# A change to a kernel

A Trainium2 kernel in raw Bass. Each change is traced through the code before it is run; then its result is given, and at the end why.

## The inputs

From the reference program:

~~~python
D_MODEL = 1024
BATCH = 1
SEQ = 512
DEPTH = 2
HEAD_DIM = 64
Q_BLOCK = 128
ROPE_THETA = 10000.0
NORM_EPS = 1e-6
A_HEADS = 4
A_V_DIM = 2 * HEAD_DIM
B_HEADS = 8
B_PATTERNS = ((128, 1), (512, 4), (2048, 16))
C_HEADS = 4
C_NOPE_DIM = 64
C_ROPE_DIM = 32
C_V_DIM = 128
C_Q_RANK = 384
C_KV_RANK = 256
D_HEADS = 4
D_HEAD_DIM = 128
MIX_WIDTH = A_HEADS * A_V_DIM + B_HEADS * HEAD_DIM
EVEN_WIDTHS = (A_HEADS * 2 * HEAD_DIM, A_HEADS * 2 * HEAD_DIM, A_HEADS * A_V_DIM,
               B_HEADS * HEAD_DIM, B_HEADS * HEAD_DIM, B_HEADS * HEAD_DIM)
ODD_WIDTHS = (C_Q_RANK, C_KV_RANK, C_ROPE_DIM,
              D_HEADS * D_HEAD_DIM, D_HEADS * D_HEAD_DIM, D_HEADS * D_HEAD_DIM)
EVEN_IN = 3072
ODD_IN = 2208
D_FF = 2816
CONV_WIDTH = 3
N_EVEN = (DEPTH + 1) // 2
N_ODD = DEPTH // 2
kernel_name = "hybrid_diff_dilated_mla_stickbreak_trunk"
_drawn_inputs = setup_inputs
def setup_inputs(seed: int = 0) -> dict:
    key = jax.random.key(seed)
    ks = iter(jax.random.split(key, 32))
    def dense(shape, fan_in):
        return jax.random.normal(next(ks), shape, jnp.float32) * (fan_in ** -0.5)
    def gain(shape):
        return 1.0 + 0.02 * jax.random.normal(next(ks), shape, jnp.float32)
    def small(shape, std):
        return std * jax.random.normal(next(ks), shape, jnp.float32)
    return {
        "x": jax.random.normal(next(ks), (BATCH, SEQ, D_MODEL), jnp.float32),
        "mix_norm_g": gain((DEPTH, D_MODEL)),
        "ffn_norm_g": gain((DEPTH, D_MODEL)),
        "final_norm_g": gain((D_MODEL,)),
        "ab_w_in": dense((N_EVEN, D_MODEL, EVEN_IN), D_MODEL),
        "a_lambda_q1": small((N_EVEN, HEAD_DIM), 0.1),
        "a_lambda_k1": small((N_EVEN, HEAD_DIM), 0.1),
        "a_lambda_q2": small((N_EVEN, HEAD_DIM), 0.1),
        "a_lambda_k2": small((N_EVEN, HEAD_DIM), 0.1),
        "a_subln_g": gain((N_EVEN, A_V_DIM)),
        "ab_w_out": dense((N_EVEN, MIX_WIDTH, D_MODEL), MIX_WIDTH),
        "cd_w_in": dense((N_ODD, D_MODEL, ODD_IN), D_MODEL),
        "c_q_norm_g": gain((N_ODD, C_Q_RANK)),
        "c_w_uq": dense((N_ODD, C_Q_RANK, C_HEADS * (C_NOPE_DIM + C_ROPE_DIM)), C_Q_RANK),
        "c_kv_norm_g": gain((N_ODD, C_KV_RANK)),
        "c_w_ukv": dense((N_ODD, C_KV_RANK, C_HEADS * (C_NOPE_DIM + C_V_DIM)), C_KV_RANK),
        "cd_w_out": dense((N_ODD, MIX_WIDTH, D_MODEL), MIX_WIDTH),
        "ffn_w_up": dense((DEPTH, D_MODEL, 2 * D_FF), D_MODEL),
        "ffn_conv_w": dense((DEPTH, CONV_WIDTH, D_FF), CONV_WIDTH),
        "ffn_conv_b": small((DEPTH, D_FF), 0.01),
        "ffn_w_down": dense((DEPTH, D_FF, D_MODEL), D_FF),
    }
def setup_inputs(seed=0):
    import zlib
    import numpy as np
    out = dict(_drawn_inputs(seed))
    spreads = {}
    factors = {'ffn_norm_g': 2.963,
     'final_norm_g': 2.995,
     'a_lambda_q1': 8.0,
     'a_subln_g': 4.072,
     'c_q_norm_g': 8.0,
     'c_kv_norm_g': 8.0,
     'ffn_conv_b': 8.0}
    for name, (base, spread) in spreads.items():
        noise = np.random.default_rng([zlib.crc32(name.encode()), seed]).standard_normal(out[name].shape)
        drawn = base * np.exp(spread * noise) if base else spread * noise
        out[name] = __import__('jax').numpy.asarray(drawn.astype(out[name].dtype))
    for name, factor in factors.items():
        out[name] = (out[name] * factor).astype(out[name].dtype)
    return out
~~~

## The kernel

This version passes the check below. Parts that the changes do not touch are left out, as marked.

~~~python
import math
from contextlib import ExitStack
import concourse.bass as bass
from concourse import mybir
SEQ, DM, DFF = 512, 1024, 2816
NT = SEQ // 128
KT = DM // 128
FT = DFF // 128
UNIT = 2048
LO_COLS = 512
IN_COLS = 4 * 384
EPS = 1e-6
# ... lines 13 to 30 left out
def trunk_program(nc, x_in, weights, consts, masks, vectors, gains, out):
    f32, f32r, bf16 = mybir.dt.float32, mybir.dt.float32r, mybir.dt.bfloat16
    ACT, ALU, AX = mybir.ActivationFunctionType, mybir.AluOpType, mybir.AxisListType
    ds = bass.ds
    n_tiles = W_ALL
    with ExitStack() as ctx:
# ... lines 37 to 41 left out
        hT_hi = sb("hT_hi", [128, KT, SEQ], f32r)
        hT_lo = sb("hT_lo", [128, KT, SEQ], f32r)
# ... lines 44 to 78 left out
        sub_gain = sb("sub_gain", [128, 128])
# ... lines 80 to 84 left out
        rstd = sb("rstd", [128, 16])
# ... lines 86 to 114 left out
        src_ready = sem("src_ready")
        turned, turn_hi, turn_lo = sem("turned"), sem("turn_hi"), sem("turn_lo")
# ... lines 117 to 135 left out
        class Own:
# ... lines 137 to 146 left out
            def loop(self, i, turns, marks):
                start, self.shift = self.n, i * marks
                def end():
                    assert self.n - start == marks, self.n - start
                    self.n, self.shift = start + turns * marks, 0
# ... lines 152 to 169 left out
        def latents_ending(n):
            return [(kind, t) for kind, t, parts in D_FILL.get(n, ()) if 1 in parts]
# ... lines 172 to 174 left out
        def c_fill(what):
            kind, t = what
            return (t, t, 0, 384) if kind == "q" else (4 + t, t, 384, 672)
# ... lines 178 to 183 left out
        def _(sp):
# ... lines 185 to 198 left out
            with sp.Fori(1, n_tiles // 2) as j:
                for slot in range(2):
                    sp.wait_ge(w_lo_ready, 2 * j + slot - 1)
                    sp.dma_start(w_raw[:, slot, :].unsqueeze(1),
                                 weights[ds(2 * j + slot, 1), :, :].rearrange("m p n -> p m n"))\
# ... lines 204 to 207 left out
            for t in range(NT):
                sp.wait_ge(front_scaled, t + 1)
                sp.wait_ge(src_ready, 5 * NT + t + 1)
# ... lines 211 to 213 left out
        def _(pool):
# ... lines 215 to 235 left out
            def rope_tile(g, t):
                pool.wait_ge(part_sum, 4 * g + (t + 1))
                src = y[:, t, ds(384 * g, 256)].rearrange("p (m d) -> p m d", m=4)
                t1, t2 = (tmp[:, j, 256 * (t % 2):256 * (t % 2) + 256].rearrange("p (m d) -> p m d", m=4) for j in range(2))
                cos, sin = (tab[:, t, :].unsqueeze(1).broadcast_to([128, 4, 64]) for tab in (cos64, sin64))
# ... lines 241 to 245 left out
                k1, k2 = (tt[:, 2:4, :].unsqueeze(2).broadcast_to([128, 2, 2, 64]) for tt in (t1, t2))
# ... lines 247 to 270 left out
            kr4 = kr.unsqueeze(2)
            t1 = c_tmp[:, 0, 0:128].rearrange("p (t d) -> p t d", t=NT).unsqueeze(2)
            t2 = c_tmp[:, 1, 0:128].rearrange("p (t d) -> p t d", t=NT).unsqueeze(2)
            c4, s4 = cos32.unsqueeze(2), sin32.unsqueeze(2)
# ... lines 275 to 280 left out
            for t in range(NT):
# ... lines 282 to 284 left out
                c4, s4 = (tab[:, t, :].unsqueeze(1).broadcast_to([128, 4, 32]) for tab in (cos32, sin32))
# ... lines 286 to 292 left out
        def _(sc):
# ... lines 294 to 333 left out
            turns = [0]
            def turn_tile(t):
                for g in range(2):
                    b = 2 * t + g
                    sc.wait_ge(turned, 8 * turns[0] + b + 1)
                    sc.activation(hT_hi[:, 4 * g:4 * g + 4, t * 128:(t + 1) * 128],
                                  ps[:, b, :].rearrange("p (j n) -> p j n", j=4), ACT.Copy).then_inc(turn_hi, 1)
            def turn():
                for t in range(NT):
                    turn_tile(t)
                turns[0] += 1
            def norm(k, n):
# ... lines 346 to 360 left out
                turn_tile(3)
                turns[0] += 1
            def half_high(count, bank, place, t):
                sc.wait_ge(half_turned, count)
                sc.activation(hT_hi[:, place:place + 4, t * 128:(t + 1) * 128],
                              ps[:, bank, :].rearrange("p (j n) -> p j n", j=4), ACT.Copy).then_inc(half_hi, 1)
            def late_half(l):
                n0, place = (W_OUT1, 0) if l else (W_OUT0, 4)
                for t in range(NT):
                    if t == 3:
                        sc.wait_ge(mm_done, 4 * (n0 + 2))
                        split_hi((n0 + 1) % 2, (n0 + 1) // 2 + 2)
                    half_high(8 * l + 5 + t, t, place, t)
            def head_highs(g):
                for m in range(2):
                    rows = slice(64 * m, 64 * m + 64)
                    sc.wait_ge(qk_turned, 3 * g + 2 * m + 1)
                    sc.activation(q_split[rows, m, :], ps[rows, 2, :], ACT.Copy, scale=0.125).then_inc(head_high, 1)
                    sc.wait_ge(qk_turned, 3 * g + 2 + m)
                    sc.activation(k_high[:, m, :], ps[:, m, :], ACT.Copy).then_inc(head_high, 1)
            def copy_low(g, u, bank):
                sc.wait_ge(mm_done, 8 * g + (u + 1))
                sc.activation(y[:, u, ds(384 * g, 384)], ps[:, bank, 0:384], ACT.Copy).then_inc(part_low, 1)
            def exp_unit(kind, g, k):
                i, m, w = unit(k)
                sc.wait_ge(max_ready, 8 * g + k + 1)
                if k >= 2:
                    sc.wait_ge(pT_ready, 8 * g + k - 1)
                if kind == "B":
                    sc.activation(probs[:, m, 0:w], ps[:, m, 0:w], ACT.Exp, bias=neg_max[:, k:k + 1])\
                      .then_inc(exp_ready, 1)
                else:
                    sc.activation(probs[:, m, 0:w], ps[:, m, 0:w], ACT.Exp, bias=neg_max[:, k:k + 1],
                                  accum_out=den[:, k:k + 1]).then_inc(exp_ready, 1)
            def copy_turned(g, k):
                i, m, w = unit(k)
                sc.wait_ge(pT_ready, 8 * g + k + 1)
                if k >= 2:
                    sc.wait_ge(pv_ready, 8 * g + k - 1)
                sc.activation(probsT[:, m, 0:w], ps[:, 2 + m, 0:w], ACT.Copy).then_inc(pT_copied, 1)
            def attention_ab(kind, g, more):
                for k in range(9):
                    if k == 0 and more:
# ... lines 404 to 409 stand in the diff
                        copy_low(g + 1, 2, 4)
# ... lines 411 to 417 stand in the diff
                        split_after(W_OUT0)
                    if k == 7 and more == "last":
                        half_high(1, 4, 0, 0)
                        half_high(2, 5, 0, 1)
                if more == "last":
                    half_high(3, 4, 0, 2)
                    half_high(4, 5, 0, 3)
                elif more:
                    copy_low(g + 2, 0, 4)
                if more:
                    head_highs(g + 1)
                    sc.wait_ge(mm_done, 8 * g + 16)
                    split_hi(1, g + 3, UNIT if more == "last" else IN_COLS)
            def attention_c(h, g):
                for s in range(2):
                    sc.wait_ge(qk_turned, 24 + 4 * (g - 8) + 2 * s + 1)
                    sc.activation(qk[0:96, s, :], ps[0:96, 4 + 2 * s, :], ACT.Copy, scale=96 ** -0.5)\
                      .then_inc(qT_ready, 1)
                for k in range(9):
                    if k < 8:
                        exp_unit("C", g, k)
                    if EARLY_FILL[g].get(k - 1) == 3:
                        split_after(W_OUT1)
                    if k >= 1:
                        copy_turned(g, k - 1)
            def mlp(l, n0):
                n1 = n0 + FT
                def pair(i, before_last_split=None):
                    for s in range(2):
                        sc.wait_ge(mm_done, 8 * i + 4 * n0 + 2 * s + 2)
                        col = V_CONV + l * FT * 4 + 4 * s
                        sc.activation(qk[:, s, :], ps[:, s, :], ACT.Identity,
                                      scale=vec[:, ds(8 * i + (col + 2), 1)],
                                      bias=vec[:, ds(8 * i + (col + 3), 1)]).then_inc(conv_started[l], 1)
                    split_after_in_loop(i, n0)
                    for s in range(2):
                        sc.wait_ge(conv_done[l], 2 * i + s + 1)
                        sc.activation(qk[:, 2 + s, :], qk[:, s, :], ACT.Silu).then_inc(silu_ready[l], 1)
                    if before_last_split:
                        before_last_split()
                    split_after_in_loop(i, n0 + 1)
                    sc.wait_ge(silu_ready[l], 2 * i + 2)
                def first_highs():
# ... lines 461 to 467 left out
                def halves(u0, kt, slot, count=4):
                    sc.activation(hT_hi[:, 4 * slot + u0:4 * slot + u0 + count, :], act[:, ds(kt, count), :], ACT.Copy)\
# ... lines 470 to 504 left out
            turns[0] += 1
# ... lines 506 to 511 left out
            copy_low(1, 0, 3)
            sc.wait_ge(lam_dots, 1)
            sc.activation(lam_s[:, 2:4], lam_s[:, 0:2], ACT.Exp).then_inc(lam_exps, 1)
            with sc.Fori(0, 4) as g:
                attention_ab("A", g, "loop")
            for g, more in ((4, "first"), (5, "next"), (6, "last"), (7, "")):
                attention_ab("B", g, more)
# ... lines 519 to 610 left out
            for t in range(NT):
# ... lines 612 to 620 left out
                sc.activation(final[:, t, 0:512], final[:, t, 0:512], ACT.Copy, scale=rstd[:, t:t + 1])\
                  .then_inc(front_scaled, 1)
        @block.vector
        def _(ve):
# ... lines 625 to 627 left out
            turns = [0]
# ... lines 629 to 635 left out
            def rsqrt(a, b):
                ve.wait_ge(sd_ready, roots[0])
                cols = slice(a, b)
                own.link(ve.reciprocal(rstd[:, cols], sd[:, cols]))
                own.link(ve.tensor_tensor(rs_a[:, cols], rstd[:, cols], rstd[:, cols], ALU.mult))
                own.link(ve.scalar_tensor_tensor(rs_a[:, cols], rs_a[:, cols], -0.5, var[:, cols], ALU.mult, ALU.mult))
                own.link(ve.scalar_tensor_tensor(rstd[:, cols], rs_a[:, cols], 1.5, rstd[:, cols], ALU.add, ALU.mult))
            def refine(a, b):
                ve.wait_ge(sd_ready, roots[0])
                cols = slice(a, b)
                own.link(ve.tensor_tensor(rs_a[:, cols], sd[:, cols], sd[:, cols], ALU.mult))
                own.link(ve.scalar_tensor_tensor(rs_a[:, cols], rs_a[:, cols], -0.5, var[:, cols], ALU.mult, ALU.mult))
                own.link(ve.scalar_tensor_tensor(rstd[:, cols], rs_a[:, cols], 1.5, sd[:, cols], ALU.add, ALU.mult))
# ... lines 649 to 652 left out
            def lows(b):
                t, g = b // 2, b % 2
                ve.wait_ge(turn_hi, 8 * turns[0] + b + 1)
                hi = hT_hi[:, 4 * g:4 * g + 4, t * 128:(t + 1) * 128]
                ve.tensor_tensor(hT_lo[:, 4 * g:4 * g + 4, t * 128:(t + 1) * 128],
                                 ps[:, b, :].rearrange("p (j n) -> p j n", j=4), hi.bitcast(f32),
                                 ALU.subtract).then_inc(turn_lo, 1)
# ... lines 660 to 666 left out
            def scale_x(k, t, dst):
                if dst is xn and t >= 2:
                    ve.wait_ge(turned, 8 * turns[0] + 2 * (t - 1))
                ve.scalar_tensor_tensor(xn[:, t % 2, :] if dst is xn else dst[:, t, :], x[:, t, :],
                                        rstd[:, t:t + 1], gain[:, :], ALU.mult, ALU.mult).then_inc(src_ready, 1)
# ... lines 672 to 674 left out
            def norm(k, n):
# ... lines 676 to 700 left out
                turns[0] += 1
# ... lines 702 to 713 left out
            def add_part(g, u):
                ve.wait_ge(mm_done, 8 * g + (u + 1))
                ve.wait_ge(part_low, 4 * (g - 1) + (u - 3))
                dst = y[:, u - 4, ds(384 * g, 384)]
                ve.tensor_tensor(dst, dst, ps[:, 4 + u % 2, 0:384], ALU.add).then_inc(part_sum, 1)
# ... lines 719 to 722 left out
                                 ps[:, bank, :].rearrange("p (j n) -> p j n", j=4), hi.bitcast(f32),
                                 ALU.subtract).then_inc(half_lo, 1)
            def add_early(n0, f, bank=None):
                c, t = f // 4, f % 4
                ve.wait_ge(mm_done, 4 * n0 + f + 1)
                xs = x[:, t, 512 * c:512 * c + 512]
                ve.tensor_tensor(xs, xs, ps[:, bank or 4 + f % 2, :], ALU.add).then_inc(early_added, 1)
            def late_half(l):
                for t in range(NT):
                    if t == 3:
                        add_early(W_OUT1 if l else W_OUT0, 7)
                    half_low(8 * l + 5 + t, t, 0 if l else 4, t)
            def max_unit(g, k):
                i, m, w = unit(k)
                ve.wait_ge(scores_ready, 8 * g + k + 1)
                ve.tensor_reduce(neg_max[:, k:k + 1], ps[:, m, 0:w], AX.X, ALU.max, negate=True).then_inc(max_ready, 1)
            def weigh_unit(g, k):
                i, m, w = unit(k)
                ve.wait_ge(exp_ready, 8 * g + k + 1)
                ve.scalar_tensor_tensor(probs[:, m, 0:w], probs[:, m, 0:w], 1.0, cmul[:, 512 - w:512],
                                        ALU.mult, ALU.mult, accum_out=den[:, k:k + 1]).then_inc(mult_ready, 1)
            def heads_out(kind, h, g, i):
                bank = ps[:, 6 + i % 2, :]
                ve.wait_ge(pv_ready, 8 * g + 2 * i + 2)
                own.link(ve.reciprocal(rden[:, 2 * i:2 * i + 2], den[:, 2 * i:2 * i + 2]))
                if kind == "A":
                    own.link(ve.tensor_scalar(o_tmp[:, :], bank[:, 128:256], rden[:, 2 * i + 1:2 * i + 2], neg_lam[:, :],
                                              ALU.mult, ALU.mult))
                    o = y[:, i, ds(384 * h, 128)]
                    own.link(ve.scalar_tensor_tensor(o, bank[:, 0:128], rden[:, 2 * i:2 * i + 1],
                                                     o_tmp[:, :], ALU.mult, ALU.add))
                    ve.scalar_tensor_tensor(o_tmp[:, :], o, 1.0, o, ALU.mult, ALU.mult,
                                            accum_out=ss[:, ds(h + 4 * i, 1)]).then_inc(o_ready, 1)
                    ve.wait_ge(o_ready, 4 * g + (i + 1))
                elif kind == "B":
                    ve.tensor_tensor(y[:, i, ds(384 * g, 128)].rearrange("p (m d) -> p m d", m=2),
                                     bank[:, 0:128].rearrange("p (m d) -> p m d", m=2),
                                     rden[:, 2 * i:2 * i + 2].unsqueeze(2).broadcast_to([128, 2, 64]),
                                     ALU.mult).then_inc(o_ready, 1)
                else:
                    ve.tensor_tensor(o_C[:, i, h * 256:(h + 1) * 256].rearrange("p (m d) -> p m d", m=2),
                                     bank[:, 0:256].rearrange("p (m d) -> p m d", m=2),
                                     rden[:, 2 * i:2 * i + 2].unsqueeze(2).broadcast_to([128, 2, 128]),
# ... lines 766 to 779 stand in the diff
                    if kind == "B" and k < 8:
                        weigh_unit(g, k)
                    if k == 1:
                        split_lo(2 * g + 3, 1, IN_COLS if more else UNIT)
                    if k == 5 and more:
                        split_lo(2 * g + 4, 0, UNIT if more == "last" else IN_COLS)
                    if k in between:
                        between[k]()
                if more == "last":
                    half_low(3, 4, 0, 2)
# ... lines 790 to 795 stand in the diff
                    ve.wait_ge(qk_turned, 24 + 4 * (g - 8) + 2 * s + 2)
                    ve.tensor_copy(qk[0:96, 2 + s, :], ps[0:96, 5 + 2 * s, :]).then_inc(kT_ready, 1)
                    if s == 0:
                        add_early(W_OUT1, 4 * (g - 8), 2)
                for k in range(11):
                    if k < 8:
                        max_unit(g, k)
                    if k >= 4 and k % 2 == 0:
                        heads_out("C", h, g, (k - 4) // 2)
                    f = EARLY_FILL[g].get(k)
                    if f is not None:
                        add_early(W_OUT1, f)
            def late_first(n, t):
                ve.wait_ge(mm_done, 4 * n + (1, 2, 3, 6)[t])
                part = x[:, t, 0:512]
                ve.tensor_tensor(part, part, ps[:, t, :], ALU.add)
            def mlp(l, n0):
                ve.sem_inc(val_bank_free[l], 2)
                n1 = n0 + FT
                def pair(i, before_values=None):
                    for s in range(2):
                        col = V_CONV + l * FT * 4 + 4 * s
                        ve.wait_ge(conv_started[l], 2 * i + s + 1)
                        own.link(ve.scalar_tensor_tensor(qk[:, s, 1:SEQ], ps[:, s, 0:SEQ - 1],
                                                         vec[:, ds(8 * i + (col + 1), 1)], qk[:, s, 1:SEQ],
                                                         ALU.mult, ALU.add))
                        ve.scalar_tensor_tensor(qk[:, s, 2:SEQ], ps[:, s, 0:SEQ - 2], vec[:, ds(8 * i + col, 1)],
                                                qk[:, s, 2:SEQ], ALU.mult, ALU.add).then_inc(conv_done[l], 1)
                    if before_values:
                        before_values()
                    for s in range(2):
                        ve.wait_ge(silu_ready[l], 2 * i + s + 1)
                        ve.wait_ge(mm_done, 8 * i + 4 * (n0 + 1) + 2 * s + 2)
                        ve.tensor_tensor(act[:, ds(2 * i + s, 1), :], ps[:, 2 + s:3 + s, :], qk[:, 2 + s:3 + s, :],
                                         ALU.mult).then_inc(val_bank_free[l], 1)
                def first_lows():
                    for u in (0, 2):
                        ve.wait_ge(act_hi[l], u + 2)
                        ve.tensor_tensor(first_lo[:, u:u + 2, :], act[:, u:u + 2, :], first_hi[:, u:u + 2, :].bitcast(f32),
                                         ALU.subtract).then_inc(act_lo[l], 2)
                with ve.Fori(0, FT // 2 - 1) as i:
                    end = own.loop(i, FT // 2 - 1, 2)
                    pair(i)
                    end()
                pair(FT // 2 - 1, first_lows)
                def lows_of(done, u0, kt, slot, count=4):
                    ve.wait_ge(act_hi[l], done)
                    places = slice(4 * slot + u0, 4 * slot + u0 + count)
                    ve.tensor_tensor(hT_lo[:, places, :], act[:, ds(kt, count), :], hT_hi[:, places, :].bitcast(f32),
# ... lines 845 to 870 left out
            scale_x(0, 1, xn)
            tile_lows(1)
            tile_variance(0, 2)
            rsqrt(2, 3)
            scale_x(0, 2, xn)
            tile_variance(0, 3)
            rsqrt(3, 4)
            scale_x(0, 3, xn)
            copy_whole(0)
            tile_lows(2)
            tile_lows(3)
            turns[0] += 1
            copy_whole(1)
            ve.wait_ge(ident_loaded, 16)
            own.mark(ve.tensor_copy(ident_bf[:, :], ident))
            ve.wait_ge(cst_loaded, 16)
            ve.wait_ge(mask_loaded, 16)
            ve.tensor_copy(mask_bf[:, :], masks_f32).then_inc(masks_ready, 1)
            ve.wait_ge(vec_loaded, 16)
            for j in range(2):
                a = V_LAM + 128 * j
                own.link(ve.tensor_tensor(o_tmp[:, 64 * j:64 * j + 64], vec[:, a:a + 64], vec[:, a + 64:a + 128], ALU.mult))
            ve.tensor_reduce(lam_s[:, 0:2], o_tmp[:, :].rearrange("p (a n) -> p a n", a=2), AX.X, ALU.add)\
              .then_inc(lam_dots, 1)
            own.mark(ve.tensor_scalar(sub_gain[:, :], vec[:, V_SUB:V_SUB + 128], 1.0 - LAM_INIT, None, ALU.mult))
            def rope(t):
                copy_whole(t)
                ve.wait_ge(turned, 8)
                ve.wait_ge(part_sum, t + 1)
                src = y[:, t, 0:256].rearrange("p (m d) -> p m d", m=4)
                t1, t2 = (xn[:, t - 2, 256 * j:256 * j + 256].rearrange("p (m d) -> p m d", m=4) for j in range(2))
                cos, sin = (tab[:, t, :].unsqueeze(1).broadcast_to([128, 4, 64]) for tab in (cos64, sin64))
                own.mark(ve.tensor_tensor(t1, src, cos, ALU.mult))
                own.mark(ve.tensor_tensor(t2[:, :, 0:32], src[:, :, 32:64], sin[:, :, 0:32], ALU.mult))
                own.link(ve.tensor_tensor(t2[:, :, 32:64], src[:, :, 0:32], sin[:, :, 32:64], ALU.mult))
                ve.tensor_tensor(stage_q(t), t1[:, 0:2, :], t2[:, 0:2, :], ALU.add).then_inc(rope_ready, 1)
                k1, k2 = (tt[:, 2:4, :].unsqueeze(2).broadcast_to([128, 2, 2, 64]) for tt in (t1, t2))
                ve.tensor_tensor(stage_k(t), k1, k2, ALU.add).then_inc(rope_ready, 1)
            rope(2)
            rope(3)
            split_lo(2, 0, IN_COLS)
            head_lows(0)
            ve.wait_ge(lam_exps, 1)
# ... lines 914 to 932 stand in the diff
            norm(1, W_OUT0 + 2)
            mlp(0, W_UP0)
            norm(2, W_DQK - 2)
            def d_key(h):
                ve.wait_ge(mm_done, 4 * ((W_DQK, W_DQK + 1, W_D23, W_D23 + 1)[h]) + 4)
                ve.tensor_copy(dk[:, h, :], ps[:, (1, 3, 5, 5)[h], :]).then_inc(d_k, 1)
            for h in range(2):
                d_key(h)
            for t in range(NT):
                ve.wait_ge(mm_done, 4 * (W_DV + 1) + t + 1)
                ve.tensor_copy(dv[:, t, :], ps[:, 4 + t, :]).then_inc(dv_copied, 1)
            def copy_latent(what):
                j, t, a, b = c_fill(what)
                ve.wait_ge(latent_sum, j + 1)
                ve.tensor_copy(c_tok[:, t, a:b], ps[:, 4 + j % 2, 0:b - a]).then_inc(c_copied, 1)
            def copy_turned(n):
                p, i, m, w = d_unit(n)
                ve.wait_ge(d_turned, n + 1)
                if n >= 2:
                    ve.wait_ge(d_pv, n - 1)
                ve.tensor_copy(probsT[:, m, 0:w], ps[:, 2 + m, 0:w]).then_inc(d_copied, 1)
            def copy_out(n):
                p, i, m, w = d_unit(n)
                ve.wait_ge(d_pv, n + 2)
                ve.tensor_copy(o_D[:, i, 256 * p:256 * p + 256], ps[:, 6 + n // 2 % 2, 0:256]).then_inc(d_out, 1)
            def turned_low(c):
                ve.wait_ge(c_hi, c + 1)
                ve.scalar_tensor_tensor(hT_lo[:, c, :], ps[:, C_BANK[c], :], vec[:, V_CG + c:V_CG + c + 1],
                                        hT_hi[:, c, :].bitcast(f32), ALU.mult, ALU.subtract).then_inc(c_lo, 1)
            for n in range(16):
                p, i, m, w = d_unit(n)
                ve.wait_ge(d_soft, n + 1)
                sp_ = d_sums[:, m, 0:w]
                ve.scalar_tensor_tensor(sp_, ps[:, m, 0:w], 0.0, tmp[:, m, 0:w], ALU.max, ALU.add).then_inc(d_sp, 1)
                ve.wait_ge(d_sp, n + 1)
                own.link(ve.tensor_tensor_scan(sp_[:, ::-1], sp_[:, ::-1], sp_[:, ::-1], 0.0, ALU.add, ALU.max))
                ve.tensor_tensor(sp_, ps[:, m, 0:w], sp_, ALU.subtract).then_inc(d_arg, 1)
                if n in (4, 7):
                    d_key(2 + n // 7)
                for what in latents_ending(n):
                    copy_latent(what)
                if n >= 2:
                    copy_turned(n - 2)
# ... lines 976 to 980 left out
                if n == 14:
                    refine(0, 4)
# ... lines 983 to 993 left out
            for t in range(NT):
                ve.wait_ge(mm_done, 4 * (W_C + 2) + 2 * t + 2)
                ve.tensor_scalar(q_tok[:, t, :], ps[:, UQ_BANK[t], 0:384], rstd[:, t:t + 1], None, ALU.mult)\
                  .then_inc(q_scaled, 1)
                if t == 0:
                    refine(4, 8)
            for t in range(NT):
                ve.wait_ge(mm_done, 4 * W_UKV + t + 1)
                kv = ps[:, UKV_BANK[t]:UKV_BANK[t] + 2, 0:384].rearrange("p c (h d) -> p c h d", h=2)
                ve.tensor_scalar(k_tok[:, t, :].rearrange("p (c h d) -> p c h d", c=2, h=2)[:, :, :, 0:64],
                                 kv[:, :, :, 0:64], rstd[:, 4 + t:5 + t], None, ALU.mult)
                ve.tensor_scalar(v_tok[:, t, :].rearrange("p (c h d) -> p c h d", c=2, h=2),
                                 kv[:, :, :, 64:192], rstd[:, 4 + t:5 + t], None, ALU.mult).then_inc(kv_scaled, 1)
# ... lines 1007 to 1019 left out
            def scale_back(t):
                ve.scalar_tensor_tensor(final[:, t, 512:1024], x[:, t, 512:1024], rstd[:, t:t + 1], gain[:, 512:1024],
                                        ALU.mult, ALU.mult).then_inc(src_ready, 1)
            for t in range(NT):
# ... lines 1024 to 1032 left out
                own.link(ve.reciprocal(rstd[:, at], sd[:, at]))
                own.link(ve.tensor_tensor(rs_a[:, at], rstd[:, at], rstd[:, at], ALU.mult))
                own.link(ve.scalar_tensor_tensor(rs_a[:, at], rs_a[:, at], -0.5, var[:, at], ALU.mult, ALU.mult))
                ve.scalar_tensor_tensor(rstd[:, at], rs_a[:, at], 1.5, rstd[:, at], ALU.add, ALU.mult)\
# ... lines 1037 to 1040 left out
        def _(pe):
            PASSES = ((hT_hi, w_hi), (hT_hi, w_lo), (hT_lo, w_hi))
            BY_UNIT = [(k, m) for k in range(4) for m in range(3)]
            LOW_LAST = [(k, m) for m in (0, 2, 1) for k in range(4)]
            turns = [0]
            def turn_tile(t, source, ready):
                for j in range(KT):
                    if j % 4 == 0:
                        ready(t, j // 4)
                    ins = pe.transpose(ps[:, 2 * t + j // 4, 128 * (j % 4):128 * (j % 4) + 128], source(t, j), ident)
                    if j % 4 == 3:
                        ins.then_inc(turned, 1)
            def turn(source, ready):
                for t in range(NT):
                    turn_tile(t, source, ready)
                turns[0] += 1
            norms = [0]
            def turn_xn(t):
                turn_tile(t, lambda t, j: xn[:, t % 2, j * 128:(j + 1) * 128],
                          lambda t, g: pe.wait_ge(src_ready, src_base() + t + 1) if g == 0 else None)
            def src_base():
                return 4 * norms[0] + (4 if norms[0] else 0)
            def last_two(n, a_part, b_part, b_ready=None, a_bank=4, a_ready=None):
                for step in ("A0", "A1", "A2", "B0", "B1", "A3", "x0", "B2", "x1", "B3"):
                    t = int(step[1])
                    if step[0] == "x":
                        if not final_norm():
                            turn_xn(t)
                        continue
                    k0, first = a_part if step[0] == "A" else b_part
                    if a_ready and step[0] == "A":
                        a_ready(t)
                    slot = (n + (step[0] == "B")) % 2
                    if step == "A0":
                        pe.wait_ge(w_lo_ready, n + 1)
                    if step == "B0":
                        pe.wait_ge(w_hi_ready, n + 2)
                        if b_ready:
                            b_ready()
                    products = LOW_LAST if step == "B0" else BY_UNIT
                    for k, m in products:
                        if step == "B0" and (k, m) == (0, 1):
                            pe.wait_ge(w_lo_ready, n + 2)
                        h, w = PASSES[m]
                        bank = t + (4 if step[0] == "B" else a_bank)
                        ins = pe.matmul(ps[:, bank, :], h[:, k0 + k, t * 128:(t + 1) * 128],
                                        w[:, slot, k * 512:(k + 1) * 512], start=first and (k, m) == products[0],
                                        stop=(step[0] == "B" or a_bank == 0) and (k, m) == products[-1])
                    ins.then_inc(mm_done, 1)
            def final_norm():
                return norms[0] == 4
            def first_tile(tile):
# ... lines 1093 to 1106 stand in the diff
                                        h[:, k, 256 * half:256 * half + 256],
                                        start=(k, m) == products[0], stop=(k, m) == products[-1])
                    if half:
# ... lines 1110 to 1116 stand in the diff
                for t in range(NT):
                    if before:
                        before(t)
                    for k in range(nk):
                        for n, (h, w) in enumerate(PASSES):
                            ins = pe.matmul(ps[:, banks[t], 0:width], h[:, k0 + k, t * 128:(t + 1) * 128],
                                            w[:, slot, k * width:(k + 1) * width],
                                            start=first and k == 0 and n == 0,
                                            stop=last and k == nk - 1 and n == 2)
                    ins.then_inc(mm_done, inc)
            def channels(slot, s, bank, pitch=256):
                for k in range(KT):
                    for n, (h, w) in enumerate(PASSES):
                        ins = pe.matmul(bank, w[:, slot, k * pitch + 128 * s:k * pitch + 128 * s + 128], h[:, k:k + 1, :],
                                        start=k == 0 and n == 0, stop=k == KT - 1 and n == 2)
                ins.then_inc(mm_done, 2)
            def tok_ready(t):
                pe.wait_ge(turn_lo, 8 * (turns[0] - 1) + 2 * t + 2)
            def half_source(l, early):
                if l == 0:
                    j0 = 0 if early else 4
                    return lambda t, j: y[:, t, 384 * (j0 + j):384 * (j0 + j) + 128]
                o = o_D if early else o_C
                return lambda t, j: o[:, t, j * 128:(j + 1) * 128]
            def turn_half(source, t, bank):
                for j in range(4):
                    ins = pe.transpose(ps[:, bank, 128 * j:128 * j + 128], source(t, j), ident)
                ins.then_inc(half_turned, 1)
            def early_turn(l, t):
                if l == 0:
                    pe.wait_ge(src_ready, 4 + t + 1)
                    if t < 2:
                        pe.wait_ge(part_sum, 4 * 7 + t + 3)
                    else:
                        pe.wait_ge(half_lo, t - 1)
                    turn_half(half_source(0, True), t, 4 + t % 2)
                else:
                    pe.wait_ge(kv_scaled, (1, 1, 3, 3)[t])
                    turn_half(half_source(1, True), t, O_BANK[t])
            def early_product(l, n0, place, f, bank=None):
                c, t = f // 4, f % 4
                if t == 0:
                    pe.wait_ge(w_lo_ready, n0 + c + 1)
# ... lines 1160 to 1189 left out
            def part_product(g, u, bank, passes, first, last):
                half, t = u // 4, u % 4
                for k in range(4):
                    for n in passes:
                        h_, w_ = PASSES[n]
                        ins = pe.matmul(ps[:, bank, 0:384], h_[:, 4 * half + k, t * 128:(t + 1) * 128],
                                        w_[:, half, k * 384:(k + 1) * 384], start=first and k == 0 and n == passes[0],
# ... lines 1197 to 1209 left out
            def turn_probs(kind, g, k):
                i, m, w = unit(k)
                if kind == "B":
# ... lines 1213 to 1220 left out
            def values(kind, g, k):
# ... lines 1222 to 1225 left out
                for b in range(i + 1):
                    if kind == "A":
                        v, o = y[:, b, ds(384 * g + 256, 128)], ps[:, 6 + i % 2, 128 * m:128 * m + 128]
                    elif kind == "B":
                        v, o = y[:, b, ds(384 * g + (256 + 64 * m), 64)], ps[:, 6 + i % 2, 64 * m:64 * m + 64]
# ... lines 1231 to 1235 left out
            def attention_ab(kind, g, more):
                for k in range(10):
                    if k < 8:
# ... lines 1239 to 1246 left out
                        if kind == "B":
# ... lines 1248 to 1252 left out
                    if k == 9 and more:
                        turn_qk(g + 1)
                    if more and k in NEXT_PART:
                        part(g + 1, NEXT_PART[k])
                    if more == "last" and k == 7:
                        early_turn(0, 0)
                        early_turn(0, 1)
                    elif more and k == 7:
                        part(g + 2, PART_AFTER[k])
                    if not more and k in OUT_FILL:
                        early_product(0, W_OUT0, 0, OUT_FILL[k])
                    if 1 <= k <= 8:
                        turn_probs(kind, g, k - 1)
                    if k >= 2:
                        values(kind, g, k - 2)
                    if more == "last" and k == 8:
                        early_turn(0, 2)
                        early_turn(0, 3)
                if more == "last":
                    early_product(0, W_OUT0, 0, 0)
                elif more:
# ... lines 1274 to 1312 left out
            def mlp(l, n0):
                def pair(i, first=False):
                    for half in range(2):
                        if first and half == 0:
                            first_tile(n0)
                            continue
                        pe.wait_ge(w_lo_ready, 2 * i + (n0 + half + 1))
                        for s in range(2):
                            if half:
                                pe.wait_ge(val_bank_free[l], 2 * i + s + 1)
                            channels(half, s, ps[:, 2 * half + s:2 * half + s + 1, :])
                    pe.wait_ge(conv_done[l], 2 * i + 2)
                pair(0, first=True)
# ... lines 1326 to 1328 left out
                def down_tile(slot, parts, last, wait_w, wait_lo, beside=False):
                    pe.wait_ge(w_lo_ready, wait_w)
                    pe.wait_ge(act_lo[l], wait_lo)
                    for c, units, first, stop, incs in parts:
                        for t in range(NT):
                            if beside and t == 2:
                                pe.wait_ge(val_bank_free[l], 2 + FT)
                            for u in units:
                                for n, (h, w) in enumerate(PASSES):
# ... lines 1338 to 1341 left out
                                    ins = pe.matmul(ps[:, 4 * c + t, :], a[:, t * 128:(t + 1) * 128],
                                                    w[:, slot, u * 512:(u + 1) * 512],
                                                    start=first and u == units[0] and n == 0,
# ... lines 1345 to 1360 left out
            def group_0(t, half, passes=(0, 2, 1), units=range(4), inc=0):
                for n in passes:
                    if n == 0:
                        pe.wait_ge(turn_hi, 2 * t + half + 1)
                    if n == 2 or t:
                        pe.wait_ge(turn_lo, 2 * t + half + 1)
                    h_, w_ = PASSES[n]
                    for k in units:
                        ins = pe.matmul(ps[:, FIRST_BANK[t], 0:384], h_[:, 4 * half + k, t * 128:(t + 1) * 128],
                                        w_[:, half, k * 384:(k + 1) * 384], start=half == 0 and n == 0 and k == 0,
                                        stop=half == 1 and n == 1 and k == 3)
                if inc:
                    ins.then_inc(mm_done, inc)
            turn_xn(0)
# ... lines 1375 to 1382 left out
            turn_xn(1)
# ... lines 1384 to 1389 left out
            turn_xn(2)
            pe.wait_ge(part_sum, 1)
            turn_xn(3)
# ... lines 1393 to 1396 left out
            turns[0] += 1
# ... lines 1398 to 1406 left out
            with pe.Fori(0, 4) as g:
                attention_ab("A", g, "loop")
            for g, more in ((4, "first"), (5, "next"), (6, "last"), (7, "")):
                attention_ab("B", g, more)
# ... lines 1411 to 1416 left out
            for half in range(2):
                pe.wait_ge(w_lo_ready, W_DV + half + 1)
                tokens_tile((W_DV + half) % 2, half == 0, half == 1, 4 * half, 4, 512, range(4, 8))
            def d_project(a, b):
                for step in range(a, b):
# ... lines 1422 to 1428 left out
                    for n, (h, w) in enumerate(PASSES):
                        ins = pe.matmul(ps[:, 4 + block % 2:5 + block % 2, :], w[:, tile % 2, col:col + 128], h[:, k:k + 1, :],
                                        start=k == 0 and n == 0, stop=k == KT - 1 and n == 2)
                    if k == KT - 1:
                        ins.then_inc(mm_done, 2)
            def latent(what, parts):
# ... lines 1435 to 1437 left out
                for part in parts:
# ... lines 1439 to 1444 left out
                    for k in ((range(cut), range(cut, KT))[part]):
                        col = width * (k - cut * part) + (3 * 384 if j >= 4 and part == 0 else 0)
                        for m, (h, w) in enumerate(PASSES):
                            ins = pe.matmul(ps[:, 4 + j % 2, 0:width], h[:, k, t * 128:(t + 1) * 128],
                                            w[:, (n + part) % 2, col:col + width],
                                            start=k == 0 and m == 0, stop=k == KT - 1 and m == 2)
# ... lines 1451 to 1507 left out
            for n in range(16):
# ... lines 1509 to 1520 left out
                for kind, t, parts in D_FILL.get(n, ()):
                    latent((kind, t), parts)
# ... lines 1523 to 1573 left out
def _weight_tiles(ab_w_in, ab_w_out, cd_w_in, c_w_uq, c_w_ukv, cd_w_out, ffn_w_up, ffn_w_down):
# ... lines 1575 to 1585 left out
    def tokens(w):
        w = w.reshape(KT, 128, -1)
# ... lines 1588 to 1591 left out
    def channels(w, width=256):
        w = w.reshape(KT, 128, -1)
# ... lines 1594 to 1600 left out
    qkv = ab_w_in[0].reshape(KT, 128, 2, 3, 4, 128).transpose(2, 4, 0, 1, 3, 5).reshape(8, 2, 4, 128, 384)
# ... lines 1602 to 1606 left out
    latent_q, latent_kv = (cd[:, a:b].reshape(KT, 128, b - a) for a, b in ((0, 384), (384, 672)))
# ... lines 1608 to 1613 left out
def kernel(x, mix_norm_g, ffn_norm_g, final_norm_g, ab_w_in, a_lambda_q1, a_lambda_k1, a_lambda_q2, a_lambda_k2,
# ... lines 1615 to 1636 left out
    args = [nc.dram_tensor(name, v.shape, mybir.dt.from_np(v.dtype), kind="ExternalInput").ap()
            for name, v in arrays.items()]
    out = nc.dram_tensor("out", (1, SEQ, DM), mybir.dt.float32, kind="ExternalOutput").ap()
# ... lines 1640 to 1642 left out
~~~

## The check

Each version is built for the chip and then run in the instruction-level simulator with its race detector on. The run must end, and the outputs must be finite and agree with the reference within bounds. A version can fail by a data race, a semaphore race, a deadlock, NaN or inf, wrong values, a read of memory that it has not written, or a refusal by the build. The simulator fills memory that was never written with NaN and refuses most reads of bytes that still belong to an earlier tile.

## Change 1, to the kernel above

~~~diff
--- before.py
+++ after.py
@@ -404,6 +404,8 @@
                         copy_low(g + 1, 1, 5)
                     if k < 8:
                         exp_unit(kind, g, k)
+                    if k == 3 and more:
+                        copy_low(g + 1, 3, 5)
                     if k >= 1:
                         copy_turned(g, k - 1)
                     if k == 1 and more:
@@ -411,7 +413,6 @@
                     if k == 1 and kind == "B" and more == "first":
                         inverse_root(0, 16)
                     if k == 3 and more:
-                        copy_low(g + 1, 3, 5)
                         sc.wait_ge(mm_done, 8 * g + 12)
                         split_hi(0, g + 3, UNIT if more == "last" else IN_COLS)
                     if k == 4 and not more:
@@ -766,14 +767,16 @@
                                      ALU.mult).then_inc(o_ready, 1)
             def attention_ab(kind, g, more, between={}):
                 for k in range(9):
-                    if k < 8:
+                    if (k == 4 or k == 7 and kind == "A") and more:
+                        add_part(g + 1, k)
+                    if 1 <= k < 8:
                         max_unit(g, k)
                     if k == 8 and more == "last":
                         half_low(1, 4, 0, 0)
                         half_low(2, 5, 0, 1)
                     if k >= 4 and k % 2 == 0:
                         heads_out(kind, g, g, (k - 4) // 2)
-                    if 4 <= k <= 7 and more:
+                    if k in (5, 6) and more:
                         add_part(g + 1, k)
                     if not more and k in OUT_ADD:
                         add_early(W_OUT0, OUT_ADD[k])
@@ -790,6 +793,7 @@
                     half_low(4, 5, 0, 3)
                 if more:
                     head_lows(g + 1)
+                    max_unit(g + 1, 0)
                 heads_out(kind, g, g, 3)
             def attention_c(h, g):
                 for s in range(2):
@@ -914,19 +918,20 @@
             own.link(ve.tensor_tensor(neg_lam[:, :], lam_s[:, 3:4], lam_s[:, 2:3], ALU.subtract))
             own.link(ve.tensor_scalar(neg_lam[:, :], neg_lam[:, :], -LAM_INIT, None, ALU.add))
             ve.wait_ge(masks_ready, 1)
+            max_unit(0, 0)
             with ve.Fori(0, 4) as g:
                 end = own.loop(g, 4, 12)
                 attention_ab("A", g, "loop")
                 end()
             variance(0, 16, 1.0 / 128)
-            def sub_norm(t):
-                for h in range(4):
-                    o = y[:, ds(t, 1), 384 * h:384 * h + 128]
-                    ins = ve.scalar_tensor_tensor(o, o, rstd[:, ds(4 * t + h, 1)], sub_gain[:, :].unsqueeze(1),
-                                                  ALU.mult, ALU.mult)
-                ins.then_inc(src_ready, 1)
-            between = {4: {3: lambda: refine(0, 16), 6: lambda: sub_norm(0)}, 5: {3: lambda: sub_norm(1), 7: lambda: sub_norm(2)},
-                       6: {3: lambda: sub_norm(3)}}
+            def sub_norm(t, h):
+                o = y[:, t, 384 * h:384 * h + 128]
+                ins = ve.scalar_tensor_tensor(o, o, rstd[:, 4 * t + h:4 * t + h + 1], sub_gain[:, :], ALU.mult, ALU.mult)
+                if h == 3:
+                    ins.then_inc(src_ready, 1)
+            def sub_norms(first):
+                return {k: lambda n=first + k: sub_norm(n // 4, n % 4) for k in range(9) if first + k < 16}
+            between = {4: {3: lambda: refine(0, 16)}, 5: sub_norms(0), 6: sub_norms(9)}
             for g, more in ((4, "first"), (5, "next"), (6, "last"), (7, "")):
                 attention_ab("B", g, more, between.get(g, {}))
             late_half(0)
@@ -1093,14 +1098,21 @@
                 slot = tile % 2
                 pe.wait_ge(w_hi_ready, tile + 1)
                 for half, s in ((0, 0), (0, 1), (1, 0), (1, 1)):
-                    pe.wait_ge(turn_lo, 8 * turns[0] + 4 * half + 4)
-                    if half == 0 and s == 0:
-                        products = [(k, m) for m in (0, 2, 1) for k in range(KT)]
+                    if half == 0:
+                        pe.wait_ge(turn_lo, 8 * turns[0] + 4)
+                    else:
+                        pe.wait_ge(turn_hi, 8 * turns[0] + 8)
+                    if s == 0:
+                        products = [(k, m) for m in ((0, 1, 2) if half else (0, 2, 1)) for k in range(KT)]
                     else:
                         products = [(k, m) for k in range(KT) for m in range(3)]
                     for k, m in products:
                         if half == 0 and s == 0 and (k, m) == (0, 1):
                             pe.wait_ge(w_lo_ready, tile + 1)
+                        if half and s == 0 and (k, m) == (0, 2):
+                            pe.wait_ge(turn_lo, 8 * turns[0] + 8)
+                        if half == 0 and s == 1 and (k, m) == (4, 0):
+                            turn_xn(3)
                         h, w = PASSES[m]
                         ins = pe.matmul(ps[:, s, 256 * half:256 * half + 256],
                                         w[:, slot, k * 256 + 128 * s:k * 256 + 128 * s + 128],
@@ -1110,7 +1122,6 @@
                         ins.then_inc(mm_done, 2)
                     elif s == 0:
                         turn_xn(2)
-                        turn_xn(3)
                 turns[0] += 1
                 norms[0] += 1
             def tokens_tile(slot, first, last, k0, nk, width, banks, before=None, offset=0, inc=1):
~~~

### Trace

1. The hunks in order.
 - ScalarE: `copy_low(g + 1, 3, 5)` moves ahead of `copy_turned(g, 2)` at k=3. Touches bank 5, y tile 3, `mm_done`, `part_low`.
 - VectorE `attention_ab`: `add_part` is now called under two conditions, `(k == 4 or k == 7 and kind == "A") and more` and `k in (5, 6) and more`. `max_unit(g, 0)` leaves the loop. Touches banks 4/5, y, `part_sum`, `neg_max`.
 - VectorE: `max_unit(g + 1, 0)` is placed after `head_lows(g + 1)`.
 - VectorE: `max_unit(0, 0)` precedes the Fori. `sub_norm` splits into single-head pieces spread over g=5 and g=6. Touches y, `rstd`, `src_ready`.
 - TensorE `first_tile`: half 1 waits on `turn_hi`, then on `turn_lo` later. Product order changes for half 1, s=0.
 - TensorE: `turn_xn(3)` moves into the (half 0, s=1) product run. Touches banks 6/7 and `turned`.

2. ScalarE move. `copy_low(g+1, 3, 5)` waits for `mm_done` at 8(g+1)+4 = 8g+12. The old code waited for the same value in the same turn, one instruction later. Could TensorE need `copy_turned(g, 2)` before part 3? The copied tile 2 feeds `values(kind, g, 2)`, issued at TensorE's k=4 after that turn's part. The map `NEXT_PART` is left out, so the position of part 3 is not printed. A part 3 issued anywhere up to the part slot of k=4 needs nothing from tile 2. No failure is visible here.

3. VectorE `add_part` calls, by hand. Python binds `and` before `or`, so the first condition reads k==4, or (k==7 and kind A), all with `more`.
 - kind A, more "loop": k=4 gives u=4; k=5 gives 5; k=6 gives 6; k=7 gives 7. Four calls, as before.
 - kind B, more "first" (g=4): k=4 gives u=4, k=5 gives 5, k=6 gives 6. At k=7 the first test fails because kind is "B", and the second fails because 7 is not in (5, 6). Three calls.
 - kind B, g=5 and g=6: the same three calls.
 - The old line `if 4 <= k <= 7 and more:` gave four calls for both kinds.

4. Does another line make the call `add_part(g + 1, 7)` for kind B? The rest of the loop body is printed: `add_early` only when `not more`, then `weigh_unit`, two `split_lo` calls, and `between[k]()`. The `between` entries for 4, 5 and 6 are `refine` and `sub_norm`, neither of which touches `part_sum`. After the loop stand the `half_low` calls, `head_lows(g + 1)`, `max_unit(g + 1, 0)` and `heads_out`. None adds the part. So `add_part(5, 7)`, `add_part(6, 7)` and `add_part(7, 7)` are never issued.

5. Who counts on those increments? `rope` waits for `part_sum` at t+1 for group 0, and `rope_tile(g, t)` waits for 4g+t+1, so the scheme is four increments per group and 32 after group 7. Group 0 gives 4, and groups 1 to 4 are added in the A turns g=0..3, giving 20. Group 5 reaches 23, group 6 reaches 26, group 7 reaches 29.
 TensorE in g=6 at k=7 runs `early_turn(0, 0)`, whose line is `pe.wait_ge(part_sum, 4 * 7 + t + 3)`: 31 for t=0 and 32 for t=1. The largest value reachable is 29. Nothing after that on VectorE adds parts, since g=7 has `more` equal to "". TensorE therefore stops there at the latest.
 The rest stops behind it: ScalarE waits in `half_high(1, 4, 0, 0)` for `half_turned` at 1, and VectorE waits in `half_low(1, 4, 0, 0)` at k=8.

6. Could it stop sooner, or turn into a race first? Bank 5 holds part 7 of group 5, and `part(g + 2, ...)` reuses banks 4/5. The waits inside `part` and `turn_qk` and the pool's calls of `rope_tile` are left out. If any of them waits for `part_sum` at 24 in the g=4 turn, the hang falls there, because the next increment, `add_part(6, 4)`, lies behind `head_lows(5)`. If instead such a wait was on a printed-count basis from ScalarE, bank 5 could be overwritten unread. `copy_low(6, 1, 5)` waits only for `mm_done`, so it does not tell. The natural guard for bank 5 after part 7 is the very `part_sum` increment that is gone, which would also hang. This cannot be settled beyond that from the printed lines.

7. The moved calls for kind A. `add_part(g+1, 4)` before `max_unit(g, 4)` needs part 4 issued before TensorE's `turn_probs(4)` at k=5. In k=5 the part stands ahead of `turn_probs`, so any slot up to there is safe. Part 7 before `max_unit(g, 7)` needs it ahead of `turn_probs(7)` at k=8; `part(g + 2, ...)` follows at k=7, and `mm_done` is counted in order, so part 7 comes no later than k=7. This is consistent.

8. `max_unit(g + 1, 0)` writes `neg_max[:, 0:1]`. Its last reader is exp 0 of group g. `exp_ready` for it precedes everything in the heads_out chain of g: `pv_ready` at 8g+2, waited for at k=4, follows exp 0. No circle appears either: unit 0 of g+1 needs `head_highs` and `head_lows`, both ahead of it, while `heads_out(..., 3)` needs only values 6 and 7 of group g, issued by k=9. Count over groups: 0 before the Fori, 1..7 at the ends with `more`, none for g=7. The marks count 12 is unchanged, since `max_unit` makes no own marks.

9. `sub_norms(0)` on g=5 gives n=0..8 at k=0..8; `sub_norms(9)` on g=6 gives n=9..15 at k=0..6. All sixteen are covered, `src_ready` still rises by four in total, and the last falls at k=6. `rstd[:, 4t+h]` was refined in g=4 through `own.link`. The operands are [128,128] SBUF with a [128,1] scalar, which is legal.

10. `first_tile`: half 0 waits for `turn_lo` at 4, which covers tiles 0 and 1. Half 1 waits for `turn_hi` at 8, and runs m=0 and m=1 (both hT_hi) first, then `turn_lo` at 8 before (0, 2). Half 1, s=1 follows it. `turn_xn(3)` needs `scale_x(3)`, which waits for `turned` at 4, already met. It writes banks 6 and 7, while the open group is in bank 1. By the Trainium skill's PSUM page a transpose's flag clears written bits only in its own bank, so that group survives. This closes.

11. Weighing: the missing `add_part(g + 1, 7)` for kind B is certain on every schedule. `part_sum` tops out at 29 against waits for 31 and 32, so TensorE is expected to stall for ever in g=6 or before. Wrong sums in y tile 3 would follow only if the run ended, which it should not. A bank 5 race beforehand is possible only through unseen lines. The forecast is a deadlock.

Verdict before the run: it deadlocks (chance of passing: 2 in 100).

### Result

The version deadlocked.

~~~text
DeadlockException: Deadlock detected!
simulate(): machine quiescent with 21 timeline(s) still parked — deadlock:
  core 0 I-2070: parked on SemWait { wait: SyncWait { sync_type: semaphore, id: 132, ant_name: Some("head_high"), wait_mode: sem_ge_imm, wait_value: Some(21), wait_reg: None }, receive_overhead_ns: 7 }
  core 0 I-3921: parked on SemWait { wait: SyncWait { sync_type: semaphore, id: 131, ant_name: Some("part_sum"), wait_mode: sem_ge_imm, wait_value: Some(24), wait_reg: None }, receive_overhead_ns: 12 }
  core 0 I-625: parked on SemWait { wait: SyncWait { sync_type: semaphore, id: 135, ant_name: Some("qk_turned"), wait_mode: sem_ge_imm, wait_value: Some(16), wait_reg: None }, receive_overhead_ns: 8 }
[cut]
~~~

## Trying a fix

Steps 3 to 5 found the missing `add_part(5, 7)`. It leaves `part_sum` at 23, below the parked 24, so step 6's earlier stop in g=4 occurs. `qk_turned` 16 matches ScalarE's `head_highs(5)`; `head_high` 21 is that call's first increment. Kind B needs its k=7 call back.

~~~diff
--- before.py
+++ after.py
@@ -777,5 +777,5 @@
                     if k >= 4 and k % 2 == 0:
                         heads_out(kind, g, g, (k - 4) // 2)
-                    if k in (5, 6) and more:
+                    if (k in (5, 6) or k == 7 and kind == "B") and more:
                         add_part(g + 1, k)
                     if not more and k in OUT_ADD:
~~~

Each group with `more` gets four sums again, once each: `part_sum` reaches 24, 28 and 32, the last being what `early_turn(0, 1)` needs. For kind B the k=7 sum keeps its old place after `max_unit(g, 7)`, while kind A keeps the new one. The remaining risk is a fault the hang hid: the early `max_unit(g + 1, 0)`, the split `sub_norm`, or `first_tile`. Their printed counts close, so a pass is likely. Chance of passing: 88 in 100.

The patched version passed the check.

The run confirms that the missing fourth sum of kind B was the fault, and it shows no second fault behind it; the patched version was not run on a chip. The patch cures the fault: it restores the sum into y tile 3 as well as the increment. It gives up nothing of the kind A moves and leaves kind B's k=7 sum in its original place. The early `max_unit(g + 1, 0)`, the `sub_norm` pieces and the `first_tile` order passed together, so none is proven alone.

## Why change 1 failed

The deciding rule comes from the code: each group must raise `part_sum` by four, because its waits go up in steps of `4 * g`. Before the change the one line `if 4 <= k <= 7 and more:` protected this, since it did not ask for the kind and gave both kinds the same four calls. A chip would hang too, as the Trainium skill's page on debugging hangs names unsatisfiable semaphore waits as a cause.

The trace in hindsight. The forecast was right. Steps 3 and 4 decided it: three calls for kind B and no other place that adds part 7.

Step 5 is false in "The largest value reachable is 29", repeated in step 11 as "`part_sum` tops out at 29". The count stops at 20 + 3 = 23, since the parts of groups 6 and 7 are not added once the engines are parked in the g = 4 turn. Its "The rest stops behind it", with ScalarE in `half_high(1, 4, 0, 0)`, is false as well: ScalarE stops earlier, in `head_highs(5)`. The same step's placing of VectorE in `half_low(1, 4, 0, 0)` at k=8 is false too: that call belongs to g = 6, and VectorE likely waits in `head_lows(5)`.

Step 6 left open an earlier stop at 24 because the waits inside `part` and `turn_qk` are left out, and the message settles it. No bank 5 race was reported first. Steps 2 and 7 rested partly on the left-out map `NEXT_PART`; the patched version keeps those moves and passed.

To carry over. When a loop condition is split by kind and by turn, list the calls made for every kind and compare the semaphore increments per group with the stride of the waits, here `4 * g + (t + 1)`. Place the stall at the first wait whose count can no longer be reached.
